# Prompt attention: producing the complement of the stick-breaking sigmoid on the scalar engine, and the synchronisation around it

A Trainium2 kernel in raw Bass, reviewed for correctness before it was run.

## The reference

~~~python
import jax, jax.numpy as jnp
from jax import lax
import numpy as np
D_MODEL = 1024
BATCH = 1
SEQ = 2048
DEPTH = 1
DEC_BATCH = 8
DEC_SEQ = 4
PAST_LEN = 2048
PAGE_SIZE = 128
PLE_DIM = 256
N_HEADS_SB = 8
HEAD_DIM_SB = 64
D_SB = N_HEADS_SB * HEAD_DIM_SB
N_GROUPS_MLP = 8
GROUP_DIM_MLP = 64
D_MLP = N_GROUPS_MLP * GROUP_DIM_MLP
D_MIX = D_SB + D_MLP
D_IN = 3 * D_SB + 2 * D_MLP
CHUNK = 128
Q_BLOCK = 128
D_FF = 2816
CONV_W = 3
EPS = 1e-6
SB_BIAS_INIT = -7.0
kernel_name = "hymba_stickbreak_chunkmlp_convffn_ple_step"
def rmsnorm(x, g):
    xf = x.astype(jnp.float32)
    xf = xf * lax.rsqrt(jnp.mean(xf * xf, axis=-1, keepdims=True) + EPS)
    return (xf * g.astype(jnp.float32)).astype(x.dtype)
def split_projection(hn, w_in):
    z = hn @ w_in
    q, k, v, u, vm = jnp.split(z, [D_SB, 2 * D_SB, 3 * D_SB, 3 * D_SB + D_MLP], axis=-1)
    heads = lambda t: t.reshape(t.shape[:-1] + (N_HEADS_SB, HEAD_DIM_SB))
    return heads(q), heads(k), heads(v), jax.nn.gelu(u), jax.nn.gelu(vm)
def stick_breaking(q, k, v, sb_bias, q_pos, k_pos):
    z = jnp.einsum('bqhd,bkhd->bhqk', q.astype(jnp.float32), k.astype(jnp.float32)) * (HEAD_DIM_SB ** -0.5)
    z = z + sb_bias.astype(jnp.float32)[None, :, None, None]
    mask = k_pos[None, :] < q_pos[:, None]
    log_1mb = jnp.where(mask, jax.nn.log_sigmoid(-z), 0.0)
    suffix = lax.cumsum(log_1mb, axis=3, reverse=True) - log_1mb
    a = jnp.where(mask, jnp.exp(jax.nn.log_sigmoid(z) + suffix), 0.0)
    o = jnp.einsum('bhqk,bkhd->bqhd', a, v.astype(jnp.float32))
    return o.astype(v.dtype)
def sb_prompt(q, k, v, sb_bias):
    b, s, h, d = q.shape
    nb = s // Q_BLOCK
    qb = jnp.moveaxis(q.reshape(b, nb, Q_BLOCK, h, d), 1, 0)
    k_pos = jnp.arange(s, dtype=jnp.int32)
    def block(args):
        q_blk, i = args
        q_pos = i * Q_BLOCK + jnp.arange(Q_BLOCK, dtype=jnp.int32)
        return stick_breaking(q_blk, k, v, sb_bias, q_pos, k_pos)
    ob = lax.map(block, (qb, jnp.arange(nb, dtype=jnp.int32)))
    return jnp.moveaxis(ob, 0, 1).reshape(b, s, h * d)
def causal_spatial_weights(w_s):
    return w_s * jnp.tril(jnp.ones((CHUNK, CHUNK), w_s.dtype))
def chunk_mlp_prompt(u, vm, w_s, b_s):
    b, s, _ = vm.shape
    vc = vm.reshape(b, s // CHUNK, CHUNK, N_GROUPS_MLP, GROUP_DIM_MLP)
    mixed = jnp.einsum('gts,bcsgd->bctgd', causal_spatial_weights(w_s), vc)
    mixed = mixed + jnp.swapaxes(b_s, 0, 1)[:, :, None]
    return u * mixed.reshape(b, s, D_MLP)
def chunk_mlp_sample(u, vm, w_s, b_s):
    b, t, _ = vm.shape
    vc = vm.reshape(b, t, N_GROUPS_MLP, GROUP_DIM_MLP)
    w = causal_spatial_weights(w_s)[:, :t, :t]
    mixed = jnp.einsum('gts,bsgd->btgd', w, vc) + jnp.swapaxes(b_s[:, :t], 0, 1)[:, :, None]
    return u * mixed.reshape(b, t, D_MLP)
def mix_merge(o_sb, o_mlp, gn_sb, gn_mlp, w_out):
    return jnp.concatenate([rmsnorm(o_sb, gn_sb), rmsnorm(o_mlp, gn_mlp)], axis=-1) @ w_out
def conv_ffn(hn, prefix, w_up, conv_w, conv_b, w_down):
    gate, up = jnp.split(hn @ w_up, 2, axis=-1)
    t = gate.shape[1]
    gp = jnp.concatenate([prefix.astype(gate.dtype), gate], axis=1)
    conv = conv_b
    for j in range(CONV_W):
        conv = conv + conv_w[j] * gp[:, j:j + t]
    y = (jax.nn.gelu(conv) * up) @ w_down
    return y, gp[:, gp.shape[1] - (CONV_W - 1):]
def per_layer_embedding(h, p_i, g, w_gate, w_proj):
    gate = jax.nn.sigmoid(rmsnorm(h, g) @ w_gate)
    return h + gate * (p_i @ w_proj)
def setup_inputs(seed: int = 0) -> dict:
    key = jax.random.key(seed)
    ks = jax.random.split(key, 28)
    f32 = jnp.float32
    nrm = lambda k, shape, scale: jax.random.normal(k, shape, f32) * scale
    n_pages = PAST_LEN // PAGE_SIZE
    n_used = DEC_BATCH * n_pages
    n_phys = n_used + n_used // 4
    page_table = jax.random.permutation(ks[0], n_phys)[:n_used].reshape(DEC_BATCH, n_pages).astype(jnp.int32)
    return {
        "x_prompt": nrm(ks[1], (BATCH, SEQ, D_MODEL), 1.0),
        "x_sample": nrm(ks[2], (DEC_BATCH, DEC_SEQ, D_MODEL), 1.0),
        "cache_k": nrm(ks[3], (DEPTH, n_phys, PAGE_SIZE, N_HEADS_SB, HEAD_DIM_SB), 1.0),
        "cache_v": nrm(ks[4], (DEPTH, n_phys, PAGE_SIZE, N_HEADS_SB, HEAD_DIM_SB), 1.0),
        "state_conv": nrm(ks[5], (DEPTH, DEC_BATCH, CONV_W - 1, D_FF), 1.0),
        "page_table": page_table,
        "p_prompt": nrm(ks[6], (DEPTH, BATCH, SEQ, PLE_DIM), 1.0),
        "p_sample": nrm(ks[7], (DEPTH, DEC_BATCH, DEC_SEQ, PLE_DIM), 1.0),
        "norm_mix_g": 1.0 + nrm(ks[8], (DEPTH, D_MODEL), 0.1),
        "w_in": nrm(ks[9], (DEPTH, D_MODEL, D_IN), D_MODEL ** -0.5),
        "sb_bias": SB_BIAS_INIT + nrm(ks[24], (DEPTH, N_HEADS_SB), 0.5),
        "gn_sb": 1.0 + nrm(ks[10], (DEPTH, D_SB), 0.1),
        "gn_mlp": 1.0 + nrm(ks[11], (DEPTH, D_MLP), 0.1),
        "w_spatial": nrm(ks[12], (DEPTH, N_GROUPS_MLP, CHUNK, CHUNK), CHUNK ** -0.5),
        "b_spatial": 1.0 + nrm(ks[13], (DEPTH, N_GROUPS_MLP, CHUNK), 0.1),
        "w_out": nrm(ks[14], (DEPTH, D_MIX, D_MODEL), D_MIX ** -0.5),
        "norm_ffn_g": 1.0 + nrm(ks[15], (DEPTH, D_MODEL), 0.1),
        "w_up": nrm(ks[16], (DEPTH, D_MODEL, 2 * D_FF), D_MODEL ** -0.5),
        "conv_w": nrm(ks[17], (DEPTH, CONV_W, D_FF), CONV_W ** -0.5),
        "conv_b": nrm(ks[18], (DEPTH, D_FF), 0.02),
        "w_down": nrm(ks[19], (DEPTH, D_FF, D_MODEL), D_FF ** -0.5),
        "norm_ple_g": 1.0 + nrm(ks[20], (DEPTH, D_MODEL), 0.1),
        "w_ple_gate": nrm(ks[21], (DEPTH, D_MODEL, D_MODEL), D_MODEL ** -0.5),
        "w_ple_proj": nrm(ks[22], (DEPTH, PLE_DIM, D_MODEL), PLE_DIM ** -0.5),
        "final_norm_g": 1.0 + nrm(ks[23], (D_MODEL,), 0.1),
    }
def reference(x_prompt, x_sample, cache_k, cache_v, state_conv, page_table, p_prompt, p_sample,
              norm_mix_g, w_in, sb_bias, gn_sb, gn_mlp, w_spatial, b_spatial, w_out,
              norm_ffn_g, w_up, conv_w, conv_b, w_down,
              norm_ple_g, w_ple_gate, w_ple_proj, final_norm_g):
    n_pages = page_table.shape[1]
    past = n_pages * PAGE_SIZE
    bp = x_prompt.shape[0]
    dec_b, dec_t = x_sample.shape[0], x_sample.shape[1]
    q_pos_s = past + jnp.arange(dec_t, dtype=jnp.int32)
    k_pos_s = jnp.arange(past + dec_t, dtype=jnp.int32)
    hp, hs = x_prompt, x_sample
    kp_l, vp_l, ks_l, vs_l, cp_l, cs_l, ms_l = [], [], [], [], [], [], []
    for i in range(DEPTH):
        q, k, v, u, vm = split_projection(rmsnorm(hp, norm_mix_g[i]), w_in[i])
        o_sb = sb_prompt(q, k, v, sb_bias[i])
        o_mlp = chunk_mlp_prompt(u, vm, w_spatial[i], b_spatial[i])
        hp = hp + mix_merge(o_sb, o_mlp, gn_sb[i], gn_mlp[i], w_out[i])
        zero_prefix = jnp.zeros((bp, CONV_W - 1, D_FF), hp.dtype)
        y, conv_p = conv_ffn(rmsnorm(hp, norm_ffn_g[i]), zero_prefix, w_up[i], conv_w[i], conv_b[i], w_down[i])
        hp = hp + y
        hp = per_layer_embedding(hp, p_prompt[i], norm_ple_g[i], w_ple_gate[i], w_ple_proj[i])
        kp_l.append(k); vp_l.append(v); cp_l.append(conv_p)
        q, k, v, u, vm = split_projection(rmsnorm(hs, norm_mix_g[i]), w_in[i])
        k_past = cache_k[i][page_table].reshape(dec_b, past, N_HEADS_SB, HEAD_DIM_SB)
        v_past = cache_v[i][page_table].reshape(dec_b, past, N_HEADS_SB, HEAD_DIM_SB)
        k_all = jnp.concatenate([k_past, k.astype(k_past.dtype)], axis=1)
        v_all = jnp.concatenate([v_past, v.astype(v_past.dtype)], axis=1)
        o_sb = stick_breaking(q, k_all, v_all, sb_bias[i], q_pos_s, k_pos_s).reshape(dec_b, dec_t, D_SB)
        o_mlp = chunk_mlp_sample(u, vm, w_spatial[i], b_spatial[i])
        hs = hs + mix_merge(o_sb.astype(hs.dtype), o_mlp, gn_sb[i], gn_mlp[i], w_out[i])
        y, conv_s = conv_ffn(rmsnorm(hs, norm_ffn_g[i]), state_conv[i], w_up[i], conv_w[i], conv_b[i], w_down[i])
        hs = hs + y
        hs = per_layer_embedding(hs, p_sample[i], norm_ple_g[i], w_ple_gate[i], w_ple_proj[i])
        ks_l.append(k); vs_l.append(v); cs_l.append(conv_s); ms_l.append(vm)
    y_prompt = rmsnorm(hp, final_norm_g)
    y_sample = rmsnorm(hs, final_norm_g)
    k_prompt = jnp.stack(kp_l)
    v_prompt = jnp.stack(vp_l)
    k_sample = jnp.stack(ks_l)
    v_sample = jnp.stack(vs_l)
    conv_prompt = jnp.stack(cp_l)
    conv_sample = jnp.stack(cs_l)
    mlp_v_sample = jnp.stack(ms_l)
    return (y_prompt, y_sample, k_prompt, v_prompt, k_sample, v_sample, conv_prompt, conv_sample, mlp_v_sample)
_drawn_inputs = setup_inputs
def setup_inputs(seed=0):
    import zlib
    import numpy as np
    out = dict(_drawn_inputs(seed))
    spreads = {}
    factors = {'conv_b': 7.062, 'norm_ple_g': 4.627}
    for name, (base, spread) in spreads.items():
        noise = np.random.default_rng([zlib.crc32(name.encode()), seed]).standard_normal(out[name].shape)
        drawn = base * np.exp(spread * noise) if base else spread * noise
        out[name] = __import__('jax').numpy.asarray(drawn.astype(out[name].dtype))
    for name, factor in factors.items():
        out[name] = (out[name] * factor).astype(out[name].dtype)
    return out
~~~

## The kernel before

This version passed the check below.

Parts that the change does not touch are left out, as marked.

~~~python
from contextlib import ExitStack
import concourse.bass as bass
from concourse import mybir
F32 = mybir.dt.float32
F32R = mybir.dt.float32r
I32 = mybir.dt.int32
ALU = mybir.AluOpType
ACT = mybir.ActivationFunctionType
AX = mybir.AxisListType
P = 128
BANK = 512
EPS = 1e-6
CHUNK_COLS = 512
class Alloc:
    def __init__(self, nc, ctx, phase):
        self.nc, self.ctx, self.phase, self.sems = nc, ctx, phase, []
    def sb(self, name, shape, dt=F32):
        return self.ctx.enter_context(self.nc.sbuf_tensor(f"{self.phase}_{name}", shape, dt))
    def bank(self, name, shape=(P, BANK)):
        return self.ctx.enter_context(self.nc.psum_tensor(f"{self.phase}_{name}", list(shape), F32))
    def sem(self, name):
        self.sems.append(self.nc.alloc_semaphore(name=f"{self.phase}_{name}"))
# ... lines 23 to 37 left out
def constants(nc, keep, T):
    with ExitStack() as ctx:
# ... lines 40 to 43 left out
        with nc.Block() as block:
            @block.sync
            def _(sp):
# ... lines 47 to 55 left out
                sp.dma_start(keep["page_table"][0:1, :], T["page_table"].rearrange("b n -> (b n)").rearrange("(a n) -> a n", a=1)).then_inc(loaded, 16)
                sp.dma_start(keep["sb_bias"][:, :], T["sb_bias"][0:1, :].to_broadcast([P, 8])).then_inc(loaded, 16)
                sp.wait_ge(loaded, 16 * 10)
            @block.gpsimd
# ... lines 60 to 77 left out
def project_mlp(nc, keep, T, D):
    NT = 17
    with ExitStack() as ctx:
# ... lines 81 to 133 left out
        XT, PT, MIXT = (D[n].rearrange("(k p) t -> p k t", p=P) for n in ("XT", "PT", "MIXT"))
# ... lines 135 to 137 left out
        COLS = (2048, 1536, 1024)
        with nc.Block() as block:
# ... lines 140 to 272 left out
            def _(act):
# ... lines 274 to 288 left out
                def tile(t, s, next_loads, v_stores, rows=P):
# ... lines 290 to 292 left out
                    act.wait_ge(acc_ready, 3 * t + 1)
                    nc.scalar.activation(vm[s][:, :], ps_acc[(3 * s) % 2][:, :], ACT.Gelu_apprx_tanh, scale=scale).then_inc(vm_ready, 1)
                    if next_loads is not None:
                        prepare(t + 1, 1 - s, next_loads)
                    act.wait_ge(acc_ready, 3 * t + 2)
                    nc.scalar.activation(u[s][:, :], ps_acc[(3 * s + 1) % 2][:, :], ACT.Gelu_apprx_tanh, scale=scale).then_inc(u_ready, 1)
                    act.wait_ge(gated, 2 * t + 2)
                    nc.scalar.activation(ps_junk[0:rows, :], o[s][0:rows, :], ACT.Square, accum_out=o_sq[s][0:rows, :]).then_inc(osq_done, 1)
                    act.wait_ge(osq_done, t + 1)
                    nc.scalar.activation(o_rms[s][0:rows, :], o_sq[s][0:rows, :], ACT.Sqrt, bias=keep["eps"][0:rows, :],
                                         scale=1.0 / 512).then_inc(rms_done, 1)
                    if next_loads is not None:
                        root_x(t + 1, 1 - s)
                    act.wait_ge(acc_ready, 3 * t + 3)
                    if v_stores is not None:
                        act.wait_ge(v_stored[s], 16 * v_stores)
                    nc.scalar.activation(v[s][:, :], ps_acc[(3 * s + 2) % 2][:, :], ACT.Copy, scale=scale).then_inc(v_ready, 1)
                    act.wait_ge(v_ready, t + 2)
                    dst = v_out[bass.ds(at, P), :] if rows == P else vs_out
# ... lines 312 to 316 left out
                for c in range(3):
                    for k in range(8):
# ... lines 319 to 321 left out
                        nc.scalar.activation(w_hi[:, k, c * BANK:(c + 1) * BANK], w_raw[n % 2][:, k % 4, :], ACT.Copy,
                                             scale=keep["cols"][:, G_MIX + k:G_MIX + k + 1]).then_inc(w_hi_done, 1)
                tile(0, 0, 1, None)
                tile(1, 1, 2, None)
# ... lines 326 to 406 left out
def project_qk(nc, keep, T, D):
    with ExitStack() as ctx:
# ... lines 409 to 427 left out
        XT = D["XT"].rearrange("(k p) t -> p k t", p=P)
        KT, QT = (D[n].rearrange("(k p) t -> p k t", p=P) for n in ("KT", "QT"))
# ... lines 430 to 432 left out
        COLS = (BANK, 0)
        with nc.Block() as block:
# ... lines 435 to 503 left out
            def _(act):
                def tile(n, s, stores, rows=P):
# ... lines 506 to 508 left out
                    if stores is not None:
                        act.wait_ge(k_stored[s], 16 * stores)
                    nc.scalar.activation(k[s][:, :], ps_k[:, :], ACT.Copy, scale=x_rs[s][:, 0:1]).then_inc(k_ready, 1)
                    act.wait_ge(k_ready, n + 1)
                    act.dma_start(ks_out if rows != P else k_out[bass.ds(at, P), :], k[s][0:rows, :]).then_inc(k_stored[s], 16)
                    act.wait_ge(q_proj, n + 1)
                    nc.scalar.activation(q[s][:, :], ps_q[:, :], ACT.Copy, scale=x_rs[s][:, 1:2]).then_inc(q_ready, 1)
                for c in range(2):
                    for kt in range(8):
# ... lines 518 to 520 left out
                        nc.scalar.activation(w_hi[:, kt, c * BANK:(c + 1) * BANK], w_raw[n][:, kt % 4, :], ACT.Copy,
                                             scale=keep["cols"][:, G_MIX + kt:G_MIX + kt + 1]).then_inc(w_hi_done, 1)
                tile(0, 0, None, 32)
                tile(1, 1, None)
# ... lines 525 to 531 left out
            def _(dve):
# ... lines 533 to 552 left out
                    nc.vector.tensor_copy(dst[s][:, :, :].rearrange("p k t -> p (k t)"), src[:, :]).then_inc(ready, 1)
                prepare(0, 0, 2, 16)
                for c in range(2):
                    for kt in range(8):
                        n = 2 * c + kt // 4
                        dve.wait_ge(w_hi_done, 8 * c + kt + 1)
                        nc.vector.scalar_tensor_tensor(
                            w_lo[:, kt, c * BANK:(c + 1) * BANK], w_raw[n][:, kt % 4, :], keep["cols"][:, G_MIX + kt:G_MIX + kt + 1],
                            f32(w_hi[:, kt, c * BANK:(c + 1) * BANK]), ALU.mult, ALU.subtract).then_inc(w_lo_done, 1)
                def step(j, odd, stored=True):
                    n = 2 * j + odd
                    before = j - 1 if stored else None
                    prepare(n + 1, 1 - odd, j + 3 if odd else j + 1, n)
                    turned(n - 1, 1 - odd, "q", before)
                    turned(n, odd, "k", (j if odd else before) if stored or j == 1 and odd else None)
                prepare(1, 1, 1, 0)
                turned(0, 0, "k", None)
                prepare(2, 0, 3, 1)
                turned(0, 0, "q", None)
                turned(1, 1, "k", None)
                step(1, 0, False)
                step(1, 1, False)
                with dve.Fori(2, 8) as j:
                    step(j, 0)
                    step(j, 1)
                turned(15, 1, "q", 7)
                turned(16, 0, "k", 7)
                turned(16, 0, "q", 7)
def attend_prompt(nc, keep, T, D):
    HEADS, NQ, LAG = 8, 16, 4
    PER = 2 * NQ
    granules = [1 + (s % NQ) // 8 for s in range(PER)]
    groups = [1 + (s % NQ) // 4 for s in range(PER)]
    evens, odds = [(n + 1) // 2 for n in groups], [n // 2 for n in groups]
    NG, NR, NE, NO = sum(granules), sum(groups), sum(evens), sum(odds)
    def before(counts, total, s):
        return sum(counts[:s]) if s >= 0 else sum(counts[:s + PER]) - total
    with ExitStack() as ctx:
        m = Alloc(nc, ctx, "at")
        k_raw, q_raw = m.sb("k_raw", [P, 2048]), m.sb("q_raw", [P, 2048])
        k_hi, k_lo, q2 = ([m.sb(f"{n}{s}", [P, 2048], F32R) for s in range(2)] for n in ("k_hi", "k_lo", "q2"))
        v = [m.sb(f"v{s}", [P, NQ, 64]) for s in range(2)]
        beta = [m.sb(f"beta{s}", [P, 2048]) for s in range(4)]
        rest = [m.sb(f"rest{s}", [P, 2048]) for s in range(4)]
        aT_even, aT_odd = ([m.sb(f"{n}{s}", [P, 4, P]) for s in range(2)] for n in ("aT_even", "aT_odd"))
        bias = [m.sb(f"bias{s}", [P, 1]) for s in range(2)]
        oT = [m.sb(f"oT{s}", [64, BANK]) for s in range(2)]
        sq = m.sb("sq", [64, BANK])
        ssum = m.sb("ssum", [64, 2048])
        far = m.sb("far", [P, P])
        far_r, ident_r = m.sb("far_r", [P, P], F32R), m.sb("ident_r", [P, P], F32R)
        ps_z = [m.bank(f"ps_z{s}", (P, 1024)) for s in range(2)]
        ps_t = [m.bank(f"ps_t{s}") for s in range(2)]
        ps_o = [m.bank(f"ps_o{s}") for s in range(2)]
        loaded, head_high, head_low, z_ready, b_done, product_done, a_done = (
            m.sem(n) for n in ("loaded", "head_high", "head_low", "z_ready", "b_done", "product_done", "a_done"))
        rest_ready, k_high = m.sem("rest_ready"), m.sem("k_high")
        turned_even, turned_odd, even_ready, odd_ready, o_ready, oT_done, osq_done, sum_done = (
            m.sem(n) for n in ("turned_even", "turned_odd", "even_ready", "odd_ready", "o_ready", "oT_done", "osq_done", "sum_done"))
        v_loaded = [m.sem(f"v_loaded{s}") for s in range(2)]
        rest_zeroed = m.sem("rest_zeroed")
        oT_stored = [m.sem(f"oT_stored{s}") for s in range(2)]
        made, cast, mean_ready, rms_done, rs_done, rs_stored = (
            m.sem(n) for n in ("made", "cast", "mean_ready", "rms_done", "rs_done", "rs_stored"))
        v_src = T["v_prompt"][0, 0].rearrange("(kt p) h d -> p kt h d", p=P)
        def iterations(eng, tick, drain=True):
            for s in range(PER):
                tick(0, s)
            with eng.Fori(1, HEADS // 2 - 1) as it:
                for s in range(PER):
                    tick(it, s)
            for s in range(PER):
                tick(HEADS // 2 - 1, s)
            for s in range(LAG + 5):
                tick(HEADS // 2, s)
        def has(it, s):
            if isinstance(it, int):
                return 0 <= PER * it + s < PER * HEADS // 2
            return True
        HIGH_PARTS, LOW_PART = 5, 8
        def group_of(it, s, r):
            counts, total = (odds, NO) if r % 2 else (evens, NE)
            slot = before(counts, total, s) + r // 2
            return total * it + slot, slot % 2
        def next_head(it, t):
            return has(it, t) and not (isinstance(it, int) and 2 * it + t // NQ + 1 >= HEADS)
        with nc.Block() as block:
            @block.sync
            def _(sp):
                def load(h):
                    rows = bass.ds(64 * h, 64)
                    for raw, src in ((k_raw, D["KT"]), (q_raw, D["QT"])):
                        for half in range(2):
                            sp.dma_start(raw[64 * half:64 * half + 64, :], src[rows, :]).then_inc(loaded, 16)
                def load_v(h, slot):
                    sp.dma_start(v[slot][:, :, :].unsqueeze(2), v_src[:, :, bass.ds(h, 1), :]).then_inc(v_loaded[slot], 16)
                def store(h, quad):
                    n = 4 * h + quad + 1
                    wait_apart(sp, oT_done, n if isinstance(n, int) else sp.snap(n))
                    sp.dma_start(D["MIXT"][bass.ds(64 * h, 64), quad * BANK:(quad + 1) * BANK], oT[quad % 2][:, :])\
                        .then_inc(oT_stored[quad % 2], 16)
                load(0)
# ... lines 655 to 675 left out
                sp.wait_ge(rs_done, 4)
                sp.dma_start(D["RSB"][:, 0:2048], beta[0][:, :]).then_inc(rs_stored, 16)
                sp.wait_ge(rs_stored, 16)
            @block.gpsimd
            def _(pool):
                nc.gpsimd.memset(far[:, :], 0.0).then_inc(made, 1)
                nc.gpsimd.memset(ssum[:, :], 0.0).then_inc(made, 1)
                for n in range(4):
                    nc.gpsimd.memset(rest[n][:, :], 0.0).then_inc(rest_zeroed, 1)
                pool.wait_ge(made, 2)
                nc.gpsimd.affine_select(out=far[:, :], in_=far[:, :], pattern=[[-1, P]], compare_op=ALU.is_gt,
                                        fill=-float(2 ** 100), base=0, channel_multiplier=1).then_inc(made, 1)
            @block.tensor
            def _(pe):
                def logits(it, s, g):
# ... lines 691 to 696 left out
                    z = ps_z[(before(granules, NG, s) + g) % 2]
                    pe.wait_ge(b_done, at + 1)
                    width = min(n - 1024 * g, 1024)
                    for c in range(0, width, BANK):
# ... lines 701 to 718 left out
                def weigh(it, s, r):
# ... lines 720 to 726 left out
                    for kt in range(4 * r, min(4 * r + 4, i + 1)):
                        last = nc.tensor.matmul(ps_o[quad % 2][0:64, i % 4 * P:(i % 4 + 1) * P], v[hs][:, kt, :],
                                                (aT_even, aT_odd)[r % 2][slot][:, kt % 4, :], start=kt == 0, stop=kt == i)
                    if i % 4 == 3 and r == groups[s % PER] - 1:
                        last.then_inc(o_ready, 1)
                def tick(it, t):
                    s = t - LAG
                    n_s = groups[s] if has(it, s) else 0
                    if n_s:
                        pe.wait_ge(a_done, PER * it + s + 1)
                        turn(it, s, 0)
                    if has(it, t):
                        logits(it, t, 0)
                    if has(it, s - 1):
                        weigh(it, s - 1, groups[(s - 1) % PER] - 1)
                    for r in range(1, min(n_s, 3)):
                        turn(it, s, r)
                    if has(it, t) and granules[t] == 2:
                        logits(it, t, 1)
                    for r in range(0, min(n_s - 1, 2)):
                        weigh(it, s, r)
                    if n_s == 4:
                        turn(it, s, 3)
                    if n_s == 4:
                        weigh(it, s, 2)
                pe.wait_ge(cast, 2)
                iterations(pe, tick)
                for c in range(4):
                    if c == 0:
                        pe.wait_ge(sum_done, 33)
                        pe.wait_ge(even_ready, NE * (HEADS // 2))
                        pe.wait_ge(odd_ready, NO * (HEADS // 2))
                    if c >= 2:
                        pe.wait_ge(rms_done, c - 1)
                    nc.tensor.matmul(ps_t[c % 2][:, :], keep["mean512"][0:64, :], ssum[:, c * BANK:(c + 1) * BANK], start=True, stop=True)\
                        .then_inc(mean_ready, 1)
            @block.scalar
            def _(act):
                def take(it, s, r):
                    at, slot = group_of(it, s, r)
                    w = min(4, s % NQ + 1 - 4 * r)
                    act.wait_ge((turned_even, turned_odd)[r % 2], at + 1)
                    nc.scalar.activation((aT_even, aT_odd)[r % 2][slot][:, 0:w, :].rearrange("p k t -> p (k t)"), ps_t[r % 2][:, 0:w * P],
                                         ACT.Copy).then_inc((even_ready, odd_ready)[r % 2], 1)
                def sigmoid(it, t, g):
                    n = P * (t % NQ + 1)
                    at = before(granules, NG, t) + g
                    w = min(n - 1024 * g, 1024)
                    act.wait_ge(z_ready, NG * it + at + 1)
                    nc.scalar.activation(beta[t % 4][:, 1024 * g:1024 * g + w], ps_z[at % 2][:, 0:w], ACT.Sigmoid,
                                         bias=bias[t // NQ][:, :]).then_inc(b_done, 1)
                def keys_high(h, slot):
                    act.wait_ge(loaded, 64 * h + 64)
                    nc.scalar.activation(k_hi[slot][:, :], k_raw[:, :], ACT.Copy).then_inc(k_high, 1)
                def one_less(it, s, g):
                    n = P * (s % NQ + 1)
                    c0, c1 = (0, min(n, 1024) - 1) if g == 0 else (1023, n - 1)
                    act.wait_ge(b_done, NG * it + before(granules, NG, s) + g + 3)
                    nc.scalar.activation(rest[s % 4][:, c0:c1], beta[s % 4][:, c0 + 1:c1 + 1], ACT.Identity, scale=-1.0, bias=1.0)\
                        .then_inc(rest_ready, 1)
                def tick(it, t):
                    s = t - LAG
                    n_s = groups[s] if has(it, s) else 0
                    if n_s:
                        take(it, s, 0)
                    if has(it, t):
                        sigmoid(it, t, 0)
                    if n_s > 1:
                        take(it, s, 1)
                    if has(it, t - 1):
                        one_less(it, t - 1, 0)
                    if n_s > 2:
                        take(it, s, 2)
                    if has(it, t) and granules[t] == 2:
                        sigmoid(it, t, 1)
                    if n_s > 3:
                        take(it, s, 3)
                    if has(it, t - 1) and granules[(t - 1) % PER] == 2:
                        one_less(it, t - 1, 1)
                    if has(it, s - 2) and (s - 2) % 4 == 3:
                        quad_out(it, (s - 2) // 4)
                    if t % NQ == HIGH_PARTS and next_head(it, t):
                        keys_high(2 * it + t // NQ + 1, 1 - t // NQ)
                def quad_out(it, quad):
                    act.wait_ge(o_ready, 8 * it + quad + 1)
                    act.wait_ge(oT_stored[quad % 2], 64 * it + 16 * (quad // 2) + 16)
                    nc.scalar.activation(oT[quad % 2][:, :], ps_o[quad % 2][0:64, :], ACT.Copy).then_inc(oT_done, 1)
                    act.wait_ge(sum_done, 8 * it + quad + 1)
                    nc.scalar.activation(sq[:, :], ps_o[quad % 2][0:64, :], ACT.Square).then_inc(osq_done, 1)
                act.sem_inc(b_done, 2)
                act.sem_inc(oT_stored[0], 16)
                act.sem_inc(oT_stored[1], 16)
                act.sem_inc(osq_done, 2)
                keys_high(0, 0)
                act.wait_ge(rest_zeroed, 4)
                iterations(act, tick)
                for c in range(4):
                    act.wait_ge(mean_ready, c + 1)
                    nc.scalar.activation(beta[0][:, c * BANK:(c + 1) * BANK], ps_t[c % 2][:, :], ACT.Sqrt, bias=keep["eps"][:, :])\
                        .then_inc(rms_done, 1)
            @block.vector
            def _(dve):
                def high_operand(h, slot, part):
                    if part == 0:
                        dve.wait_ge(loaded, 64 * h + 64)
                        done = nc.vector.tensor_copy(q2[slot][:, :], q_raw[:, :])
                    elif part == 1:
                        dve.wait_ge(head_high, 3 * h + 1)
                        done = nc.vector.tensor_tensor(q2[slot][64:P, :], q_raw[64:P, :], f32(q2[slot][64:P, :]), ALU.subtract)
                    else:
                        done = nc.vector.tensor_scalar(bias[slot][:, :], keep["sb_bias"][:, bass.ds(h, 1)], 1.0, None, ALU.mult)
                    done.then_inc(head_high, 1)
                def low_keys(h, slot):
                    dve.wait_ge(k_high, h + 1)
                    nc.vector.tensor_tensor(k_lo[slot][:, :], k_raw[:, :], f32(k_hi[slot][:, :]), ALU.subtract).then_inc(head_low, 1)
                def weights(it, s):
                    n = P * (s % NQ + 1)
                    dve.wait_ge(product_done, PER * it + s + 1)
                    nc.vector.tensor_tensor(rest[s % 4][:, 0:n], rest[s % 4][:, 0:n], beta[s % 4][:, 0:n], ALU.mult).then_inc(a_done, 1)
                def product(it, s):
                    n = P * (s % NQ + 1)
                    r = rest[s % 4][:, 0:n - 1][:, ::-1]
                    dve.wait_ge(rest_ready, NG * it + before(granules, NG, s) + granules[s % PER])
                    nc.vector.tensor_tensor_scan(r, r, r, 1.0, ALU.mult, ALU.min).then_inc(product_done, 1)
                def tick(it, t):
                    s = t - LAG
                    if has(it, t - 2):
                        product(it, t - 2)
                    if has(it, t - 3):
                        weights(it, t - 3)
                    if has(it, s - 3) and (s - 3) % 4 == 3:
                        add_square(it, (s - 3) // 4)
                    part = t % NQ - HIGH_PARTS
                    if 0 <= part < 3 and next_head(it, t):
                        high_operand(2 * it + t // NQ + 1, 1 - t // NQ, part)
                    if t % NQ == LOW_PART and next_head(it, t):
                        low_keys(2 * it + t // NQ + 1, 1 - t // NQ)
                def add_square(it, quad):
                    dve.wait_ge(osq_done, 8 * it + quad + 3)
                    cols = slice(quad % 4 * BANK, (quad % 4 + 1) * BANK)
                    nc.vector.tensor_tensor(ssum[:, cols], ssum[:, cols], sq[:, :], ALU.add).then_inc(sum_done, 1)
                dve.sem_inc(sum_done, 1)
                dve.wait_ge(made, 3)
                nc.vector.tensor_copy(far_r[:, :], far[:, :]).then_inc(cast, 1)
                nc.vector.tensor_copy(ident_r[:, :], keep["ident"][:, :]).then_inc(cast, 1)
                for part in range(3):
                    high_operand(0, 0, part)
                low_keys(0, 0)
                iterations(dve, tick)
                for c in range(4):
                    dve.wait_ge(rms_done, c + 1)
                    nc.vector.reciprocal(beta[0][:, c * BANK:(c + 1) * BANK], beta[0][:, c * BANK:(c + 1) * BANK]).then_inc(rs_done, 1)
def attend_sample(nc, keep, T, D):
    GROUPS, PB, STEPS, RING = 2, 4, 16, 8
    KEYS = 2048
    with ExitStack() as ctx:
        m = Alloc(nc, ctx, "as")
        pages = [m.sb(f"pages{s}", [P, 4, BANK]) for s in range(RING)]
        kT4 = [m.sb(f"kT4{s}", [P, 4, BANK]) for s in range(2)]
        q_block = m.sb("q_block", [P, 4, PB, 32])
        k_new = m.sb("k_new", [P, 4, 4 * PB])
        v_new = m.sb("v_new", [4, PB, BANK])
        beta, rest = m.sb("beta", [P, KEYS + 4]), m.sb("rest", [P, KEYS + 4])
        aT = m.sb("aT", [P, 16, P])
        aT_new = m.sb("aT_new", [4, P])
        own = m.sb("own", [P, BANK])
        row_head, row_bias, biases = m.sb("row_head", [P, 8]), m.sb("row_bias", [P, 1]), m.sb("biases", [P, 8])
        row_query, before = m.sb("row_query", [P, 4]), m.sb("before", [P, 4])
        merge = m.sb("merge", [P, 4 * PB])
        mixT, sq = m.sb("mixT", [P, 4, 32]), m.sb("sq", [P, 4, 32])
# ... lines 897 to 908 left out
        N_MASKS = 10
        caches = [T[n][0].rearrange("n p h d -> p n (h d)") for n in ("cache_k", "cache_v")]
        v_src = T["v_sample"][0].rearrange("b t h d -> t b (h d)")
        def load_pages(eng, g, part, odd):
            with eng.Fori(0, STEPS // RING) as turn:
                for slot in range(odd, RING, 2):
                    wait_apart(eng, page_used, eng.snap(2 * STEPS * g + STEPS * part + RING * turn + slot + 1))
                    for p in range(4):
                        at = 16 * PB * g + 4 * (RING // PB) * turn + 16 * (slot % PB) + 4 * (slot // PB) + p
                        page = eng.value_load(keep["page_table"][0:1, bass.ds(at, 1)], min_val=0, max_val=159)
                        eng.dma_start(pages[slot][:, p:p + 1, :], caches[part][:, bass.ds(page, 1), :])\
                            .then_inc(page_loaded[slot], 16)
        with nc.Block() as block:
            @block.sync
# ... lines 923 to 935 left out
            def _(pe):
# ... lines 937 to 948 left out
                with pe.Fori(0, GROUPS) as g:
# ... lines 950 to 977 left out
                    pe.wait_ge(aT_even, 3 * g + 2)
                    nc.tensor.transpose(ps_t[0][0:4, 0:P], beta[:, KEYS:KEYS + 4], keep["ident"][:, :]).then_inc(a_turned, 1)
                    for k in range(STEPS):
                        j, bi = k // PB, k % PB
# ... lines 982 to 1004 left out
            def _(act):
                def sigmoid(g, j):
                    cols = slice(j * BANK, (j + 1) * BANK)
                    act.wait_ge(z_done, STEPS * g + PB * (j + 1) + 2)
                    nc.scalar.activation(beta[:, cols], ps_z[j][:, :], ACT.Sigmoid, bias=row_bias[:, :]).then_inc(b_done, 1)
                    act.wait_ge(b_done, 4 * g + j + 1)
                    if j < 3:
                        nc.scalar.activation(rest[:, cols], beta[:, cols], ACT.Identity, scale=-1.0, bias=1.0).then_inc(rest_done, 1)
                act.sem_inc(kT_odd, 1)
                act.wait_ge(masks, N_MASKS)
                with act.Fori(0, GROUPS) as g:
# ... lines 1016 to 1025 left out
                    act.wait_ge(new_done, g + 1)
                    nc.scalar.activation(beta[:, KEYS:KEYS + 4], ps_new[:, 0:4], ACT.Sigmoid, bias=row_bias[:, :]).then_inc(b_new_done, 1)
                    act.wait_ge(new_masked, g + 1)
                    nc.scalar.activation(rest[:, 1536:KEYS + 4], beta[:, 1536:KEYS + 4], ACT.Identity, scale=-1.0, bias=1.0).then_inc(rest_done, 1)
                    for r in (1, 3):
                        act.wait_ge(a_turned, 5 * g + r + 1)
                        nc.scalar.activation(aT[:, 4 * r:4 * r + 4, :], ps_t[1][:, :].rearrange("p (k t) -> p k t", k=4), ACT.Copy)\
                            .then_inc(aT_odd, 1)
                act.wait_ge(mean_ready, 1)
                nc.scalar.activation(rms[:, :], ps_new[:, 0:32], ACT.Sqrt, bias=keep["eps"][:, :]).then_inc(rms_done, 1)
            @block.gpsimd
            def _(pool):
# ... lines 1038 to 1042 left out
            def _(dve):
# ... lines 1044 to 1046 left out
                nc.vector.tensor_reduce(merge[:, :].rearrange("p (b q) -> p b q", b=PB), ident[:, :].rearrange("p (b h q) -> p b q h", b=PB, h=8),
                                        AX.X, ALU.add).then_inc(masks, 1)
                nc.vector.memset(before[:, :], 0.0).then_inc(masks, 1)
                dve.wait_ge(masks, 5)
                for t in range(3):
                    nc.vector.tensor_reduce(before[:, t:t + 1], row_query[:, t + 1:4], AX.X, ALU.add).then_inc(masks, 1)
                nc.vector.tensor_tensor(biases[:, :], row_head[:, :], keep["sb_bias"][:, :], ALU.mult).then_inc(masks, 1)
                dve.wait_ge(masks, 9)
                nc.vector.tensor_reduce(row_bias[:, :], biases[:, :], AX.X, ALU.add).then_inc(masks, 1)
# ... lines 1056 to 1058 left out
                with dve.Fori(0, GROUPS) as g:
# ... lines 1060 to 1072 left out
                    dve.wait_ge(b_new_done, g + 1)
                    nc.vector.tensor_tensor(beta[:, KEYS:KEYS + 4], beta[:, KEYS:KEYS + 4], before[:, :], ALU.mult).then_inc(new_masked, 1)
                    dve.wait_ge(rest_done, 4 * g + 4)
                    r = rest[:, :][:, ::-1]
                    nc.vector.tensor_tensor_scan(r, r, r, 1.0, ALU.mult, ALU.min).then_inc(product_done, 1)
                    dve.wait_ge(product_done, g + 1)
                    nc.vector.tensor_tensor(beta[:, 0:KEYS + 3], beta[:, 0:KEYS + 3], rest[:, 1:KEYS + 4], ALU.mult).then_inc(a_done, 1)
                    for r in (0, 2):
                        dve.wait_ge(a_turned, 5 * g + r + 1)
# ... lines 1082 to 1094 left out
def finish_tokens(nc, keep, T, D):
    NB, TB, NJ = 5, 416, 22
    SLABS, UNITS = 88, 76
    O_AT, U_AT, D_AT, P_AT = 0, 8, 52, 76
    OU, UU, DU, PU = 0, 8, 52, 60
    MIX_ORDER = (4, 5, 6, 7, 0, 1, 2, 3)
    MIX_AT = 2
    with ExitStack() as ctx:
# ... lines 1103 to 1141 left out
        XT, PT, MIXT = (D[n].rearrange("(k p) t -> p k t", p=P) for n in ("XT", "PT", "MIXT"))
        def col(n, count=1):
            return keep["cols"][:, bass.ds(n, count)]
        STEPS, STEPS_LAST = 5, 11
        with nc.Block() as block:
# ... lines 1147 to 1194 left out
            def _(pe):
# ... lines 1196 to 1221 left out
                def turn_out(b):
                    for tt in range(4):
                        w = P if tt < 3 else 32
                        for half in range(2):
# ... lines 1226 to 1228 left out
                            for k in range(4):
                                done = nc.tensor.transpose(ps_t[half][0:w, k * P:(k + 1) * P],
                                                           h[:, 4 * half + k, tt * P:tt * P + w], keep["ident"][:, :])
                            done.then_inc(y_turned, 1)
                def other_products(b):
                    q4, u0 = b * (SLABS // 4), b * UNITS
# ... lines 1235 to 1243 left out
                    for mt in range(8):
                        for r in range(3):
# ... lines 1246 to 1251 left out
                            for kt in range(8 * r, min(8 * r + 8, NJ)):
                                k = (D_AT + 3 * mt + r) % 4
                                done = split_product(nc, acc[(DU + mt) % 4][:, 0:TB], tile_of(w_hi[k], kt % 8), tile_of(w_lo[k], kt % 8),
                                                     f_hi[:, kt, :], f_lo[:, kt, :], kt == 0, kt == NJ - 1)
                            done.then_inc(slab_done, 1)
                    for q in range(4):
                        for e in range(2):
# ... lines 1259 to 1266 left out
                        for e in range(2):
                            for kt in range(2):
                                at = kt * 2 * P + e * P
                                done = split_product(nc, acc[(PU + 4 * q + 2 + e) % 4][:, 0:TB], w_hi[k][:, at:at + P], w_lo[k][:, at:at + P],
                                                     f_hi[:, kt, :], f_lo[:, kt, :], kt == 0, kt == 1)
                        done.then_inc(slab_done, 1)
                pe.sem_inc(slab_done, 2)
                pe.sem_inc(y_turned, 1)
                pe.wait_ge(st_loaded, 16)
                for j in range(NJ):
                    done = nc.tensor.transpose(ps_t[0][:, 16 * j:16 * j + 16], state_raw[:, j * P:(j + 1) * P], keep["ident"][0:16, 0:16])
                done.then_inc(st_turned, 1)
                out_products(0, False)
                with pe.Fori(0, NB - 1) as b:
# ... lines 1281 to 1285 left out
                for n in range(6):
# ... lines 1287 to 1290 left out
                    for j in range(4 * n, min(4 * n + 4, NJ)):
                        done = nc.tensor.transpose(ps_t[n % 2][0:18, (j % 4) * P:(j % 4 + 1) * P], last_rows[:, j, :], keep["ident"][:, :])
                    done.then_inc(rows_turned, 1)
            @block.scalar
            def _(act):
# ... lines 1296 to 1300 left out
                def root(b, norm):
                    act.wait_ge(sum_ready, 3 * b + norm + 1)
                    nc.scalar.activation(rs[:, :], ps_sum[:, 0:TB], ACT.Sqrt, bias=keep["eps"][:, :]).then_inc(rms_done, 1)
                def residual(b, norm, mt, unit, gain):
                    square(b, norm, mt, acc_free, UNITS * b + unit + mt + 5)
                    nc.scalar.activation(x_hi[:, mt, :], h[:, mt, :], ACT.Copy, scale=col(gain + mt)).then_inc(xhi_done, 1)
                def mix_high(b, i):
                    kt = MIX_ORDER[i]
# ... lines 1309 to 1313 left out
                    else:
                        nc.scalar.activation(f_hi[:, MIX_AT + kt, :], mix[:, kt, :], ACT.Copy, scale=col(G_OUT + kt)).then_inc(mix_hi, 1)
                def load_mix(at):
                    act.dma_start(mix[:, :, :], MIXT[:, :, bass.ds(at, TB)]).then_inc(mix_loaded, 16)
# ... lines 1318 to 1341 left out
                def other_acts(b, last):
# ... lines 1343 to 1348 left out
                    with act.Fori(0, NJ // 2) as jj:
                        for e in range(2):
                            j = 2 * jj + e
                            wait_apart(act, conv_step, steps + per * (j + 1))
                            nc.scalar.activation(c[e][:, 0:TB], c[e][:, 0:TB], ACT.Gelu_apprx_tanh, bias=col(CONV_B0 + j)).then_inc(gelu_done, 1)
                            wait_apart(act, f_ready, NJ * b + j + 1)
                            nc.scalar.activation(f_hi[:, bass.ds(j, 1), :], u[e][:, 0:TB].unsqueeze(1), ACT.Copy).then_inc(fhi_done, 1)
# ... lines 1356 to 1358 left out
                    for q in range(4):
                        for e in range(2):
# ... lines 1361 to 1363 left out
                            act.wait_ge(acc_free, UNITS * b + PU + 4 * q + e + 5)
                            nc.scalar.activation(c[e][:, 0:TB], c[e][:, 0:TB], ACT.Sigmoid).then_inc(sig_done, 1)
                        if q == 2 and not last:
                            load_x(b + 1, nxt)
# ... lines 1368 to 1391 left out
            def _(dve):
                def split(q4, k, start=False):
# ... lines 1394 to 1396 left out
                    nc.vector.tensor_copy(w_hi[k % 4][:, :], raw[k % 4][:, :]).then_inc(hi_split, 1)
                def done(q4, k):
                    dve.wait_ge(slab_done, 4 * q4 + k + 3)
                def mult(out, a, b):
# ... lines 1401 to 1565 left out
def program(nc, T):
    D = {n: nc.dram_tensor(n, s, F32, kind="Internal").ap() for n, s in
# ... lines 1568 to 1583 left out
_OUTS = (
# ... lines 1585 to 1589 left out
def kernel(**inputs):
# ... lines 1591 to 1595 left out
    for name, value in inputs.items():
        a = np.ascontiguousarray(value)
        arrays[f"in_{name}_dram"] = a
        T[name] = nc.dram_tensor(f"in_{name}_dram", a.shape, mybir.dt.from_np(a.dtype), kind="ExternalInput").ap()
    for name, shape in _OUTS:
        T[name] = nc.dram_tensor(f"out_{name}_dram", shape, F32, kind="ExternalOutput").ap()
# ... lines 1602 to 1605 left out
~~~

## The change

The change removes the `one_less` pass, which read `beta` back from SBUF to form 1 - beta one tick later. The scalar engine now computes 1 - sigmoid(z) as sigmoid(-z) straight from the logits in PSUM, right after beta, using `scale=-1.0` and a new `minus_bias` column. This drops the `rest_ready` semaphore and a same-engine wait. The scan on the vector engine now waits on `b_done` alone.

~~~diff
--- before.py
+++ after.py
@@ -594,9 +594,9 @@
         v = [m.sb(f"v{s}", [P, NQ, 64]) for s in range(2)]
         beta = [m.sb(f"beta{s}", [P, 2048]) for s in range(4)]
         rest = [m.sb(f"rest{s}", [P, 2048]) for s in range(4)]
         aT_even, aT_odd = ([m.sb(f"{n}{s}", [P, 4, P]) for s in range(2)] for n in ("aT_even", "aT_odd"))
-        bias = [m.sb(f"bias{s}", [P, 1]) for s in range(2)]
+        bias, minus_bias = ([m.sb(f"{n}{s}", [P, 1]) for s in range(2)] for n in ("bias", "minus_bias"))
         oT = [m.sb(f"oT{s}", [64, BANK]) for s in range(2)]
         sq = m.sb("sq", [64, BANK])
         ssum = m.sb("ssum", [64, 2048])
         far = m.sb("far", [P, P])
@@ -605,9 +605,9 @@
         ps_t = [m.bank(f"ps_t{s}") for s in range(2)]
         ps_o = [m.bank(f"ps_o{s}") for s in range(2)]
         loaded, head_high, head_low, z_ready, b_done, product_done, a_done = (
             m.sem(n) for n in ("loaded", "head_high", "head_low", "z_ready", "b_done", "product_done", "a_done"))
-        rest_ready, k_high = m.sem("rest_ready"), m.sem("k_high")
+        k_high = m.sem("k_high")
         turned_even, turned_odd, even_ready, odd_ready, o_ready, oT_done, osq_done, sum_done = (
             m.sem(n) for n in ("turned_even", "turned_odd", "even_ready", "odd_ready", "o_ready", "oT_done", "osq_done", "sum_done"))
         v_loaded = [m.sem(f"v_loaded{s}") for s in range(2)]
         rest_zeroed = m.sem("rest_zeroed")
@@ -773,18 +773,15 @@
                     at = before(granules, NG, t) + g
                     w = min(n - 1024 * g, 1024)
                     act.wait_ge(z_ready, NG * it + at + 1)
                     nc.scalar.activation(beta[t % 4][:, 1024 * g:1024 * g + w], ps_z[at % 2][:, 0:w], ACT.Sigmoid,
-                                         bias=bias[t // NQ][:, :]).then_inc(b_done, 1)
+                                         bias=bias[t // NQ][:, :])
+                    c0, skip = (0, 1) if g == 0 else (1023, 0)
+                    nc.scalar.activation(rest[t % 4][:, c0:c0 + w - skip], ps_z[at % 2][:, skip:w], ACT.Sigmoid, scale=-1.0,
+                                         bias=minus_bias[t // NQ][:, :]).then_inc(b_done, 1)
                 def keys_high(h, slot):
                     act.wait_ge(loaded, 64 * h + 64)
                     nc.scalar.activation(k_hi[slot][:, :], k_raw[:, :], ACT.Copy).then_inc(k_high, 1)
-                def one_less(it, s, g):
-                    n = P * (s % NQ + 1)
-                    c0, c1 = (0, min(n, 1024) - 1) if g == 0 else (1023, n - 1)
-                    act.wait_ge(b_done, NG * it + before(granules, NG, s) + g + 3)
-                    nc.scalar.activation(rest[s % 4][:, c0:c1], beta[s % 4][:, c0 + 1:c1 + 1], ACT.Identity, scale=-1.0, bias=1.0)\
-                        .then_inc(rest_ready, 1)
                 def tick(it, t):
                     s = t - LAG
                     n_s = groups[s] if has(it, s) else 0
                     if n_s:
@@ -792,18 +789,14 @@
                     if has(it, t):
                         sigmoid(it, t, 0)
                     if n_s > 1:
                         take(it, s, 1)
-                    if has(it, t - 1):
-                        one_less(it, t - 1, 0)
                     if n_s > 2:
                         take(it, s, 2)
                     if has(it, t) and granules[t] == 2:
                         sigmoid(it, t, 1)
                     if n_s > 3:
                         take(it, s, 3)
-                    if has(it, t - 1) and granules[(t - 1) % PER] == 2:
-                        one_less(it, t - 1, 1)
                     if has(it, s - 2) and (s - 2) % 4 == 3:
                         quad_out(it, (s - 2) // 4)
                     if t % NQ == HIGH_PARTS and next_head(it, t):
                         keys_high(2 * it + t // NQ + 1, 1 - t // NQ)
@@ -833,9 +826,10 @@
                     elif part == 1:
                         dve.wait_ge(head_high, 3 * h + 1)
                         done = nc.vector.tensor_tensor(q2[slot][64:P, :], q_raw[64:P, :], f32(q2[slot][64:P, :]), ALU.subtract)
                     else:
-                        done = nc.vector.tensor_scalar(bias[slot][:, :], keep["sb_bias"][:, bass.ds(h, 1)], 1.0, None, ALU.mult)
+                        nc.vector.tensor_scalar(bias[slot][:, :], keep["sb_bias"][:, bass.ds(h, 1)], 1.0, None, ALU.mult)
+                        done = nc.vector.tensor_scalar(minus_bias[slot][:, :], keep["sb_bias"][:, bass.ds(h, 1)], -1.0, None, ALU.mult)
                     done.then_inc(head_high, 1)
                 def low_keys(h, slot):
                     dve.wait_ge(k_high, h + 1)
                     nc.vector.tensor_tensor(k_lo[slot][:, :], k_raw[:, :], f32(k_hi[slot][:, :]), ALU.subtract).then_inc(head_low, 1)
@@ -845,9 +839,9 @@
                     nc.vector.tensor_tensor(rest[s % 4][:, 0:n], rest[s % 4][:, 0:n], beta[s % 4][:, 0:n], ALU.mult).then_inc(a_done, 1)
                 def product(it, s):
                     n = P * (s % NQ + 1)
                     r = rest[s % 4][:, 0:n - 1][:, ::-1]
-                    dve.wait_ge(rest_ready, NG * it + before(granules, NG, s) + granules[s % PER])
+                    dve.wait_ge(b_done, NG * it + before(granules, NG, s) + granules[s % PER] + 2)
                     nc.vector.tensor_tensor_scan(r, r, r, 1.0, ALU.mult, ALU.min).then_inc(product_done, 1)
                 def tick(it, t):
                     s = t - LAG
                     if has(it, t - 2):
~~~

## The check

The check is the build for the chip, then a run in the instruction-level simulator with its race detector on. The run must end, and the outputs must be finite and agree with the reference within bounds. The ways it can end:

A. it passes
B. a data race: two accesses to the same memory (SBUF, PSUM or DRAM) that nothing orders, a PSUM bank conflict among them
C. a semaphore race: a wait that different increments can meet, or an increment or clear that is not ordered with a wait and can change what the wait sees
D. deadlock or hang: instructions wait on each other for ever, whether the build finds the cycle, the simulator stops, or the run times out
E. NaN or inf turns up in an output or on the way
F. wrong values: finite, but they differ from the reference by more than the check allows
G. a read of memory that was never written or still holds another tile's data, or an access out of bounds
H. the build refuses the kernel: no space, an operand or instruction that the hardware rules do not allow, or a check of the builder such as low-precision accumulation
I. the chip stops the program with an error

## The review, before the run

**Logit banks.** Both sigmoids read `ps_z[at % 2]`, and only the second carries `.then_inc(b_done, 1)`. PE reuses a bank after `pe.wait_ge(b_done, at + 1)`. With the two credits from `act.sem_inc(b_done, 2)`, that means granule `at - 2` has finished both reads. Safe, given that ScalarE is a strict FIFO.

**Scan wait.** `b_done` after the last granule of step s is `NG*it + before + granules + 2`, which is exactly the new wait. It covers both `rest` and the uncounted `beta` write ahead of it. The count is right on every trip.

**Indices.** For g = 0, z columns 1..w-1 go to rest 0..w-2. For g = 1, z column 0 (key 1024) goes to rest column 1023. This matches the old `c0, c1` ranges. Column n-1 keeps finite old data and meets beta = 0, since the last key is masked for every query row.

**Numerics.** sigmoid(-z-b) equals 1 - sigmoid(z+b). A masked logit of -2^100 gives 1. No inf or NaN is expected.

**Bias columns.** `bias` loses its own increment, but `minus_bias` follows it in the same queue and carries `head_high`, so the total of three per head is unchanged. ACT reaches both columns through `z_ready`, and PE's `head_high` wait is in left-out lines. A detector that does not take in-order completion for granted could complain here, but this is a lesser doubt.

**WAR on `beta[t % 4]`.** The last reader is `weights(t-4)`. `take(it, s, 0)` waits on `turned_even`, which follows PE's wait on `a_done` for s = t-4. Safe.

**WAR on `rest[t % 4]`.** This place deserves the least trust. LAG is 4 and there are four `rest` buffers, so steps t and s = t-4 share one. After `weights`, that buffer holds the finished attention weights of s. PE's `turn(it, s, r)` transposes them in groups of four 128-column tiles, so group r covers columns 512r upward.

The old `one_less(it, t - 1, 0)` wrote the buffer a tick later. By then every `take` of step t-5 had already waited for its transposes. The new write sits inside `sigmoid(it, t, 0)`, in the same tick as the transposes of s.

ACT order in tick t: `take(it, s, 0)`, `sigmoid(it, t, 0)`, `take(it, s, 1)`, `take(it, s, 2)`, and so on.
PE order in tick t: `turn(it, s, 0)`, `logits(it, t, 0)`, `weigh(it, s - 1, ...)`, `turn(it, s, 1)`, and so on.

The new write waits only for `turned_even` of group 0 and for `z_ready` of `logits(it, t, 0)`. Both are signalled before PE issues `turn(it, s, 1)`. The wait on `turned_odd` that would order the two is in `take(it, s, 1)`, after the write.

First case, it = 0, t = 8, s = 4:
- `groups[4]` is 2, and `turn(0, 4, 1)` reads `rest[0]` columns 512..639.
- `sigmoid(0, 8, 0)` has w = 1024 and writes `rest[0]` columns 0..1022.

Nothing orders this PE read against this ACT write. The same holds for every s % 16 from 4 to 11, in every head.

The beta activation issued first only gives PE some time. PE still has `weigh` and its waits to pass, and time is not an ordering edge. If the write wins, complements replace finished weights.

**Other widths.** For s % 16 in 12..15, t % 16 is 0..3, so the write stays below column 511 and misses groups 1 to 3. The g = 1 write follows `take(it, s, 2)`, and no step with two granules at t has four groups at s. Safe.

**Deadlock.** No new wait cycle appears: waits were removed, and `b_done` still advances once per granule. **Space.** Two extra [128, 1] tiles are negligible.

Chances: A 4%, B 89%, C 1%, D 1%, E 0.5%, F 3%, G 0.5%, H 0.5%, I 0.5%.

Forecast: B

## The result

The version failed with a data race.

~~~text
RaceCondition: Single-core race (core 0)
WRITE(at_rest0) without proper synchronization with prior op READ(at_rest0) which is PE instruction #2621, but this WRITE is only synchronized with PE instructions through #2616.
Prior Instruction I-2554 :  PE Matmult out=[dt.float32@at_ps_t1_set:[[512, 128], [1, 128]]] in=[dt.float32@keep_ident_set:[[128, 128], [1, 128]], dt.float32@at_rest0_set+512:[[2048, 128], [1, 128]]] start_tensor_calc=True stop_tensor_calc=True is_transpose=True tile_size=(128, 128) tile_position=(0, 0)  update:S[at_turned_odd]++1
Current Instruction I-5719 : ACT Activation out=[dt.float32@at_rest0_set:[[2048, 128], [1, 1023]]] in=[dt.float32@at_ps_z0_set+1:[[1024, 128], [1, 1023]], dt.float32@at_minus_bias0_set:[[1, 128], [1, 1]], -1, 0] func=ActivationFunctionType.Sigmoid  update:S[at_b_done]++1
~~~

## The repair

A later version passed the same check. Against the failing version:

~~~diff
--- before.py
+++ after.py
@@ -573,19 +573,19 @@
                 step(1, 0, False)
                 step(1, 1, False)
                 with dve.Fori(2, 8) as j:
                     step(j, 0)
                     step(j, 1)
                 turned(15, 1, "q", 7)
                 turned(16, 0, "k", 7)
                 turned(16, 0, "q", 7)
 def attend_prompt(nc, keep, T, D):
-    HEADS, NQ, LAG = 8, 16, 4
+    HEADS, NQ, LAG = 8, 16, 3
     PER = 2 * NQ
     granules = [1 + (s % NQ) // 8 for s in range(PER)]
     groups = [1 + (s % NQ) // 4 for s in range(PER)]
     evens, odds = [(n + 1) // 2 for n in groups], [n // 2 for n in groups]
     NG, NR, NE, NO = sum(granules), sum(groups), sum(evens), sum(odds)
     def before(counts, total, s):
         return sum(counts[:s]) if s >= 0 else sum(counts[:s + PER]) - total
     with ExitStack() as ctx:
         m = Alloc(nc, ctx, "at")
@@ -838,22 +838,22 @@
                     dve.wait_ge(product_done, PER * it + s + 1)
                     nc.vector.tensor_tensor(rest[s % 4][:, 0:n], rest[s % 4][:, 0:n], beta[s % 4][:, 0:n], ALU.mult).then_inc(a_done, 1)
                 def product(it, s):
                     n = P * (s % NQ + 1)
                     r = rest[s % 4][:, 0:n - 1][:, ::-1]
                     dve.wait_ge(b_done, NG * it + before(granules, NG, s) + granules[s % PER] + 2)
                     nc.vector.tensor_tensor_scan(r, r, r, 1.0, ALU.mult, ALU.min).then_inc(product_done, 1)
                 def tick(it, t):
                     s = t - LAG
+                    if has(it, t - 1):
+                        product(it, t - 1)
                     if has(it, t - 2):
-                        product(it, t - 2)
-                    if has(it, t - 3):
-                        weights(it, t - 3)
+                        weights(it, t - 2)
                     if has(it, s - 3) and (s - 3) % 4 == 3:
                         add_square(it, (s - 3) // 4)
                     part = t % NQ - HIGH_PARTS
                     if 0 <= part < 3 and next_head(it, t):
                         high_operand(2 * it + t // NQ + 1, 1 - t // NQ, part)
                     if t % NQ == LOW_PART and next_head(it, t):
                         low_keys(2 * it + t // NQ + 1, 1 - t // NQ)
                 def add_square(it, quad):
                     dve.wait_ge(osq_done, 8 * it + quad + 3)
~~~

## Which parts matter

Each of these was run through the same check:

- only the part of the repair at lines 582 to 582 (from `HEADS, NQ, LAG = 8, 16, 4`) of the failing version: passed the check
- only the part of the repair at lines 847 to 850 (from `if has(it, t - 2):`) of the failing version: failed with a data race, as before

## Why

`rest` has four buffers and `LAG` is 4. Step t therefore uses the same buffer as step s = t - 4, which PE transposes in the same tick t.

Before the change this was safe. `one_less(it, t - 1, 0)` filled `rest[(t - 1) % 4]` in tick t. ACT had run every `take` of that buffer's previous holder, step t - 5, one tick earlier. Each `take` waits on `turned_even` or `turned_odd`, so PE's reads were ordered before the write.

The change moved the write into `sigmoid(it, t, 0)`, one tick earlier for the same buffer. In ACT's queue it now stands after `take(it, s, 0)` but before `take(it, s, 1)`. The only PE signals of tick t that ACT has waited for by then are group 0's transposes and `z_ready` of `logits(it, t, 0)`. In PE's queue, `turn(it, s, 1)` comes after both.

The message fits t = 8, s = 4:

- **The read.** It starts at `at_rest0_set+512`, covers 128 columns and updates `S[at_turned_odd]`. Step 4 has `groups[4]` = 2, and its second group holds only tile 4, so that one transpose would carry the increment.
- **The write.** It covers 1023 columns of `at_rest0` and reads `at_ps_z0_set+1` and `at_minus_bias0`. At t = 8, w is 1024, `t // NQ` is 0 and granule 8 falls in bank 0.
- **The gap from #2616 to #2621.** After `logits(it, 8, 0)`, PE runs `weigh(it, 3, 0)`, which is four matmuls, and then the transpose. If #2616 is the last matmul of the logits and waits are not numbered, the transpose is #2621 exactly.

The numbering is an inference, because the bodies of `logits` and `turn` are left out. The message does not say which trip of `it` was caught.

The repair that decides is `HEADS, NQ, LAG = 8, 16, 3`, which passed alone. Step t - 4 is now transposed and taken in tick t - 1. Step 4's `take(it, s, 1)` stands in tick 7 and the overwrite of `rest[0]` in tick 8. ACT has waited for every transpose of the old holder before it writes, whatever the group. In tick t itself PE reads `rest[(t - 3) % 4]`, another buffer. This is a real ordering through existing semaphores, so it cures the fault rather than silencing the check.

The vector-engine lines, `product(it, t - 1)` and `weights(it, t - 2)`, have nothing to do with it. Alone they failed as before. They finish the weights one tick earlier, which restores the one-tick gap before PE's transposes. That this is for speed is likely but not shown.

Without them the order still closes. Vector tick t does `weights(it, t - 3)`, and PE's tick t waits for it through `a_done`.

## On a chip

Nothing in the code holds the write back until `turn(it, s, 1)` is done, so on a chip ACT could replace finished weights with new complements before PE transposes them, giving wrong attention output without an error. The Trainium skill's big-picture page calls unsynchronised access to the same memory by two engines a real hazard. Whether the write would ever win is not shown: ACT first runs the beta activation, while PE has a short stretch of work, and whatever waits stand in the left-out lines, before the transpose.

## The review in hindsight

The review was right, and the tool named the pair it had worked out: "`turn(0, 4, 1)` reads `rest[0]` columns 512..639" against "`sigmoid(0, 8, 0)` has w = 1024 and writes `rest[0]` columns 0..1022".

The deciding step was to write out the ACT and PE orders of one tick side by side. That showed the `turned_odd` wait in `take(it, s, 1)` standing after the new write. It also rejected the beta activation as protection: "time is not an ordering edge".

It took the trip as it = 0. The buffer, the columns and the bias slot agree with t = 8.

Its lesser doubt, the uncounted `bias` write covered by the later `minus_bias` increment, drew no complaint from the check. The repaired version keeps that form and passed.

## What to carry to other kernels

When a write moves earlier in a software pipeline, count again how many steps lie between a buffer's last reader and its next writer, and compare that with the number of buffers. If the reader works in pieces, find the wait for each piece in the writer's own queue: a wait on the first piece does not cover the later ones. Deleting a pass can also delete an ordering that its place in the queue, behind other waits, gave a ring of buffers, even when every input of the new code is waited for correctly.
